# A change to a kernel

A Trainium2 kernel in raw Bass. Each change is traced through the code before it is run; then its result is given, and at the end why.

## The inputs

From the reference program:

~~~python
D_MODEL = 1024
BATCH = 1
SEQ = 256
DEPTH = 2
HEAD_DIM = 64
A_HEADS = 8
A_KV = 2
B_HEADS = 8
B_KV = 2
C_HEADS = 4
C_KV = 2
C_V_DIM = 2 * HEAD_DIM
WINDOW = 128
BLOCK = 128
GRID_W = 64
ROPE_THETA = 10000.0
NUM_BUCKETS = 32
MAX_DISTANCE = 128
N_BIAS_HEADS = B_HEADS + C_HEADS
D_FF = 2816
N_BRANCH = 3
BRANCH_WIDTH = 512
EPS = 1e-6
A_Q_W = A_HEADS * HEAD_DIM
A_KV_W = A_KV * HEAD_DIM
B_Q_W = B_HEADS * HEAD_DIM
B_KV_W = B_KV * HEAD_DIM
C_Q_W = C_HEADS * 2 * HEAD_DIM
C_K_W = C_KV * 2 * HEAD_DIM
C_V_W = C_KV * C_V_DIM
IN_SIZES = (A_Q_W, A_KV_W, A_KV_W, B_Q_W, B_KV_W, B_KV_W, C_Q_W, C_K_W, C_V_W, N_BRANCH * D_MODEL)
IN_COLS = sum(IN_SIZES)
CTX_LEN = 256
N_MIXERS = 2
N_FNET_LAYERS = (DEPTH + 1) // 2
N_RWKV_LAYERS = DEPTH // 2
N_VRES_LAYERS = N_RWKV_LAYERS - 1
FNET_GROUPS = 4
FNET_GROUP_DIM = D_MODEL // FNET_GROUPS
HEAD_SIZE = 64
N_HEADS = D_MODEL // HEAD_SIZE
D_DECAY_LORA = 64
D_AAA_LORA = 64
D_MV_LORA = 32
D_GATE_LORA = 128
N_DIRS = 2
def setup_inputs(seed=0):
    out = dict(first_inputs(seed))
    for name, value in second_inputs(seed + 1).items():
        if name != "x":
            out[name + "_2"] = value
    return out
def setup_inputs(seed=0):
    import zlib
    import numpy as np
    out = dict(_drawn_inputs(seed))
    spreads = {}
    factors = {'norm_ffn1': 3.62,
     'qnorm_a': 8.0,
     'knorm_a': 8.0,
     'sink_b': 33.778,
     'subln_c': 12.517,
     'norm_ffn2': 4.301,
     'ada_b_2': 4.118,
     'fnet_bo_2': 8.0,
     'rw_w1_2': 4.464,
     'rw_w2_2': 3.807,
     'rw_lnx_w_2': 3.604,
     'rw_lnx_b_2': 39.504}
    for name, (base, spread) in spreads.items():
        noise = np.random.default_rng([zlib.crc32(name.encode()), seed]).standard_normal(out[name].shape)
        drawn = base * np.exp(spread * noise) if base else spread * noise
        out[name] = __import__('jax').numpy.asarray(drawn.astype(out[name].dtype))
    for name, factor in factors.items():
        out[name] = (out[name] * factor).astype(out[name].dtype)
    return out
~~~

## The kernel

This version passes the check below. Parts that the changes do not touch are left out, as marked.

~~~python
import math
from contextlib import ExitStack
import numpy as np
import concourse.bass as bass
from concourse import mybir
F32 = mybir.dt.float32
F32R = mybir.dt.float32r
ALU = mybir.AluOpType
ACT = mybir.ActivationFunctionType
AX = mybir.AxisListType
P = 128
D = 1024
KT = D // P
# ... lines 14 to 30 left out
BIAS_HEADS = 12
BW = 3 * P
# ... lines 33 to 40 left out
        self.sem = sem
        self.count = 0
    def up(self):
        self.count += 1
        return self.sem, 1
# ... lines 46 to 51 left out
class Early:
    def __init__(self, program):
        p = self.p = program
        self.gain, self.dft = p.bias[:, 0:D], p.bias[:, D:D + 6 * SEQ].rearrange("p (k c) -> p k c", k=2)
        self.bias = p.bias[:, 2560:2560 + 3 * NB]
        self.hT = p.bias[:, 2560:4608].rearrange("p (k c) -> p k c", k=KT)
# ... lines 58 to 70 left out
    def up(self, name):
        return self.p.early[name].up()
    def on_act(self, act, n):
        p = self.p
        if n == 0:
            for t in range(TT):
                act.dma_start(p.resid[:, (2 + t) * D:(3 + t) * D], p.io["ctx"][t * P:(t + 1) * P]).then_inc(*p.consts_loaded.dma())
            act.dma_start(self.bias, p.io["ada_b"][0]).then_inc(*p.params_loaded.dma())
# ... lines 79 to 82 left out
        elif n == 2:
# ... lines 84 to 87 left out
        elif n == 3:
            self.wait(act, "ctx_meant", 1)
            act.activation(self.roots, self.sums, ACT.Sqrt).then_inc(*self.up("ctx_rooted"))
        elif n in (6, 7):
# ... lines 92 to 94 left out
            for k in range(KT):
                last = act.activation(self.hT[:, k, t * P:(t + 1) * P], p.psum[:, 6 + k // 4, (k % 4) * P:(k % 4 + 1) * P],
                                      ACT.Identity, bias=p.modcol[:, 0, 1, k:k + 1], scale=p.scol[:, 0, 1, k:k + 1])
            last.then_inc(*self.up("ctx_featured"))
    def on_pe(self, pe, n):
# ... lines 100 to 109 left out
        elif n in (6, 7):
# ... lines 111 to 119 left out
    def on_dve(self, dve, n):
        p = self.p
        if n == 2:
            dve.wait_ge(p.params_loaded.sem, self.params)
            dve.wait_ge(p.ve.sem, self.loaded)
            dve.tensor_tensor(self.mod_all, self.mod_all, self.bias, ALU.add).then_inc(*self.up("mod_added"))
        elif n == 3:
            self.wait(dve, "ctx_squared", 2)
            dve.tensor_scalar(self.sums, self.sums, 1.0 / D, EPS, ALU.mult, ALU.add).then_inc(*self.up("ctx_meant"))
        elif n in (4, 5):
# ... lines 130 to 142 left out
class Program:
    def __init__(self, nc, io, ctx):
        self.nc, self.io = nc, io
        self.ctx = ctx
        def sb(name, cols):
            return ctx.enter_context(nc.sbuf_tensor(name, [P, cols], F32))
# ... lines 149 to 155 left out
        self.bias = self.last.enter_context(nc.sbuf_tensor("bias", [P, BIAS_HEADS * BW], F32))
# ... lines 157 to 165 left out
        self.psum = ctx.enter_context(nc.psum_tensor("banks", [P, 8, NB], F32))
# ... lines 167 to 229 left out
    def scratch(self, *parts):
        self.stage.close()
        self.scratches += 1
        return [self.stage.enter_context(self.nc.sbuf_tensor(f"scratch{self.scratches}_{i}", [P, cols], dtype))
# ... lines 234 to 239 left out
    def meet(self, eng, before=None):
        waited = self.waited.setdefault(eng, {})
        for sem, count in self.so_far() if before is None else before:
# ... lines 243 to 247 left out
    def bank(self, b, n=1):
# ... lines 249 to 296 left out
    def to_features(self, xn, hT, n_tiles, scale, shift=None):
# ... lines 298 to 313 left out
        def _(dve):
            for g, (t, h) in enumerate(groups):
# ... lines 316 to 318 left out
                ins = nc.vector.tensor_tensor(out, src, bc(scale(t)[:, 4 * h:4 * h + 4], P), ALU.mult)
# ... lines 320 to 328 left out
        before = (self.ve.count, self.se.count, self.ge.count)
# ... lines 330 to 395 left out
    def seam(self, params, n):
# ... lines 397 to 435 left out
        def on_dve(dve, rest_half):
# ... lines 437 to 445 left out
            def low(t):
                for h in range(2):
                    wait(dve, self.parts_high, 2 * t + h + 1)
                    dve.tensor_tensor(part(self.h_lo, t, h), turned(t, h), part(self.h_hi, t, h).bitcast(F32), ALU.subtract)\
# ... lines 450 to 473 left out
    def ffn(self, stage, ada=None, inner=None):
# ... lines 475 to 502 left out
        def round_half(act, i):
            if i >= 4:
                act.wait_ge(*used(i - 4))
            elif free[i][1] is not None:
# ... lines 507 to 509 left out
        def rest_half(dve, i):
            dve.wait_ge(self.rounded.sem, round0 + i + 1)
            hi, lo = split[i % 4]
            dve.tensor_tensor(lo, source(i), hi.bitcast(F32), ALU.subtract).then_inc(*self.rest.up())
# ... lines 514 to 531 left out
            def up(n, i, t):
                hi, lo = split[i % 4]
                for j in range(2):
                    k = 2 * (i % 4) + j
                    at = k * SEQ + t * P
                    last = product(pe, self.psum[:, (n % 2) * 2 + t, :], h_hi[:, at:at + P], h_lo[:, at:at + P],
                                   hi[:, j * NB:(j + 1) * NB], lo[:, j * NB:(j + 1) * NB], k == 0, k == KT - 1)
                return last
# ... lines 540 to 622 left out
        def _(dve):
            def save(n):
                dve.wait_ge(self.turn_saved.sem, tsave0 + n + 1)
                out = hid_lo[:, 2 * n:2 * n + 2, :]
                nc.vector.tensor_tensor(out, self.psum[:, 4 + n % 2, :].rearrange("p (a b) -> p a b", a=2),
                                        hid_hi[:, 2 * n:2 * n + 2, :].bitcast(F32), ALU.subtract).then_inc(*self.hid_split.up())
# ... lines 629 to 656 left out
    def load_bias(self):
# ... lines 658 to 675 left out
        def _(pool):
# ... lines 677 to 679 left out
            pool.dma_start(self.bias[:, :].rearrange("p (h c) -> p h c", h=BIAS_HEADS), bass.AP(rows.tensor, 0, [[1, P], [NB, BIAS_HEADS], [1, BW]]))\
                .then_inc(*self.bias_moved.dma())
    def bias_pair(self, m):
        return self.bias[:, :].rearrange("p (h c) -> p h c", h=BIAS_HEADS)[:, 2 * m:2 * m + 2, :]
# ... lines 684 to 694 left out
    def place_bias(self):
        nc = self.nc
        bias = self.bias[:, :].rearrange("p (h c) -> p h c", h=BIAS_HEADS)
        @self.block.gpsimd
        def _(pool):
            win = bias[:, 0:8, :]
# ... lines 701 to 706 left out
    def mixer(self, layer, stage):
# ... lines 708 to 711 left out
        A = self.arena
# ... lines 713 to 721 left out
        bias = self.bias[:, :].rearrange("p (h c) -> p h c", h=BIAS_HEADS)
# ... lines 723 to 761 left out
        def evacuated(pe, start):
            if start in column_units:
                wait(pe, self.gated, column_order.index(column_units[start]) + 1)
            elif start in branch_units:
# ... lines 766 to 777 left out
        def _(pe):
# ... lines 779 to 851 left out
            def turn_keys(branch):
# ... lines 853 to 855 left out
                elif branch == "A":
# ... lines 857 to 953 left out
        def _(act):
            rounded = [0]
            def evacuate(start):
# ... lines 957 to 961 left out
                else:
# ... lines 963 to 965 left out
                    act.activation(gates[branch][:, :, s * NB:(s + 1) * NB], src, ACT.Tanh, scale=0.5)\
# ... lines 967 to 989 left out
            def exps(ph):
# ... lines 991 to 993 left out
                for i in range(8):
# ... lines 995 to 997 left out
                    act.activation(probs[:, i, :], src, ACT.Exp, bias=negm[:, i:i + 1],
                                   scale=0.125 if branch == "A" else 1.0, accum_out=den[:, i:i + 1]).then_inc(*self.expd.up())
                if branch == "B":
                    act.activation(snk, snk, ACT.Exp).then_inc(*self.sunk.up())
                if ph == 0:
                    wait(act, self.lam_ready, 1)
                    act.activation(lam2[:, 0:2], lam2[:, 0:2], ACT.Exp).then_inc(*self.sunk.up())
# ... lines 1005 to 1053 left out
        def _(dve):
# ... lines 1055 to 1069 left out
            def to(upto):
                while rest[0] < min(upto, N_HALVES):
# ... lines 1072 to 1076 left out
                    dve.tensor_tensor(lo, source(i), hi.bitcast(F32), ALU.subtract).then_inc(*self.rest.up())
                    rest[0] += 1
            def maxima(ph):
# ... lines 1080 to 1086 left out
                else:
                    if ph == 0 and layer == 0:
                        dve.wait_ge(self.ge.sem, bias_placed)
                    if branch == "B":
                        then(dve.scalar_tensor_tensor(out=probs, in0=self.psum[:, 4:8, :].rearrange("p b (m k) -> p (b m) k", m=2),
                                                      scalar=0.125, in1=bias[:, 0:8, w0:w0 + SEQ], op0=ALU.mult, op1=ALU.add))
                    else:
                        for h in range(2):
                            then(dve.scalar_tensor_tensor(
                                out=probs[:, 4 * h:4 * h + 4, :],
                                in0=self.psum[:, 4 + 2 * h:6 + 2 * h, :].rearrange("p b (m k) -> p (b m) k", m=2),
                                scalar=0.125, in1=bias[:, 8:12, w0:w0 + SEQ], op0=ALU.mult, op1=ALU.add))
# ... lines 1099 to 1106 left out
            def outputs(ph):
# ... lines 1108 to 1110 left out
                if ph == 0:
                    wait(dve, self.sunk, 1)
                    then(dve.tensor_tensor(lam[:, 0:1], lam2[:, 1:2], lam2[:, 0:1], ALU.subtract))
# ... lines 1114 to 1160 left out
            def low(n, place, dst, high, bank):
                to(place + 3)
                wait(dve, self.parts_high, 5 + n)
                dve.tensor_tensor(dst, self.psum[:, bank:bank + 2, :].rearrange("p b c -> p (b c)"), high.bitcast(F32),
                                  ALU.subtract).then_inc(*self.parts_low.up())
# ... lines 1166 to 1274 left out
    def fourier(self):
        nc, io, ve = self.nc, self.io, self.ve
        early = self.early_stage
        A = self.arena
# ... lines 1279 to 1342 left out
        def _(act):
# ... lines 1344 to 1352 left out
            def features(t):
                wait(act, self.features, t + 1)
                for k in range(KT):
                    last = act.activation(hx[:, k, t * P:(t + 1) * P], self.psum[:, 2 * t + k // 4, (k % 4) * P:(k % 4 + 1) * P],
                                          ACT.Identity, bias=self.modcol[:, 0, 0, k:k + 1], scale=self.scol[:, 0, 0, k:k + 1])
# ... lines 1358 to 1420 left out
    def experts(self, layer, lhs, ready, mix_gate, mix_bias, between=None):
        nc, io = self.nc, self.io
        S = 2 if layer == 0 else 1
# ... lines 1424 to 1427 left out
        A = self.arena
# ... lines 1429 to 1449 left out
        before = self.so_far()
        def wait(eng, name, n):
            eng.wait_ge(self.moe[name].sem, base[name] + n)
        def up(name):
            return self.moe[name].up()
# ... lines 1455 to 1606 left out
        def _(act):
            for t, (s, _) in enumerate(tile_of):
# ... lines 1609 to 1613 left out
                for k in range(KT):
                    last = act.activation(hT[:, k, t * P:(t + 1) * P], self.psum[:, 2 * t + k // 4, (k % 4) * P:(k % 4 + 1) * P],
                                          ACT.Identity, bias=self.modcol[:, 3, s, k:k + 1], scale=self.scol[:, 1, s, k:k + 1])
                last.then_inc(*up("featured"))
            wait(act, "less_max", 1)
            act.activation(aff, aff, ACT.Exp).then_inc(*up("expd"))
# ... lines 1620 to 1622 left out
            def save_gathered(g, m, bank):
                wait(act, "gathered", 4 * g + m + 1)
                for kk in range(2):
# ... lines 1626 to 1628 left out
                    for s in range(S):
                        last = act.activation(dst[:, s], src[:, s], ACT.Identity, bias=self.modcol[:, 3, s, k:k + 1],
                                              scale=self.scol[:, 1, s, k:k + 1])
# ... lines 1632 to 1643 left out
        def _(dve):
# ... lines 1645 to 1669 left out
            dve.tensor_tensor(aff, logits, bc(by_tile[0], NE), ALU.subtract).then_inc(*up("less_max"))
# ... lines 1671 to 1759 left out
    def rwkv_inputs(self, norms):
        nc, io, ve, se = self.nc, self.io, self.ve, self.se
        n_t, T4 = 4, 4 * P
        A = self.arena
# ... lines 1764 to 1769 left out
        self.masks = self.tiles(14592, 4, P)
# ... lines 1771 to 1799 left out
        def _(pe):
# ... lines 1801 to 1839 left out
            def free_for_k(t):
                if t < 2:
                    wait(pe, self.saved, t + 1)
                elif t == 2:
# ... lines 1844 to 1869 left out
        def _(act):
            def features(t, bank):
                wait(act, self.features, t + 1)
                for k in range(4 if t < 2 else 8):
                    s = t // 2
                    last = act.activation(hT[:, k, t * P:(t + 1) * P], self.psum[:, bank + k // 4, (k % 4) * P:(k % 4 + 1) * P], ACT.Identity,
                                          bias=self.modcol[:, 0, s, k:k + 1], scale=self.scol[:, 0, s, k:k + 1])
# ... lines 1877 to 1909 left out
        def _(dve):
# ... lines 1911 to 1914 left out
            def modulation(g, bank, end, bias, n):
                dve.wait_ge(self.chunks_used.sem, end)
                dve.tensor_tensor(mod[:, g, :], self.psum[:, bank, :], bias, ALU.add).then_inc(*mods["aff_ready"].up())
# ... lines 1918 to 1934 left out
            def sub(out, a, b):
                dve.tensor_tensor(out, a, b, ALU.subtract).then_inc(*ve.up())
            def neg(out, a):
                dve.tensor_scalar(out, a, -1.0, None, ALU.mult).then_inc(*ve.up())
            def shift_rows(q):
                ks = slice(2 * q, 2 * q + 2)
                if q < 2:
                    h = hT[:, ks, xs].rearrange("p k (r c) -> p k r c", c=64)
                    o = xx[:, ks, xs].rearrange("p k (r c) -> p k r c", c=64)
                    to, fr, edge = ((slice(1, 64), slice(0, 63), slice(0, 1)) if q == 0 else
                                    (slice(0, 63), slice(1, 64), slice(63, 64)))
                    sub(o[:, :, :, to], h[:, :, :, fr], h[:, :, :, to])
                    neg(o[:, :, :, edge], h[:, :, :, edge])
                else:
                    to, fr, edge = ((slice(64, 256), slice(0, 192), slice(0, 64)) if q == 2 else
                                    (slice(0, 192), slice(64, 256), slice(192, 256)))
                    sub(xx[:, ks, to], hT[:, ks, fr], hT[:, ks, to])
                    neg(xx[:, ks, edge], hT[:, ks, edge])
            def shift_context():
                for ks, to, fr, edge in ((slice(0, 4), slice(257, 512), slice(256, 511), slice(256, 257)),
                                         (slice(4, 8), slice(256, 511), slice(257, 512), slice(511, 512))):
                    sub(xx[:, ks, to], hT[:, ks, fr], hT[:, ks, to])
                    neg(xx[:, ks, edge], hT[:, ks, edge])
            def mixed(j, dst, n_cols, c):
                for k in (2 * c, 2 * c + 1):
                    last = dve.scalar_tensor_tensor(out=dst[:, k, 0:n_cols], in0=xx[:, k, 0:n_cols], scalar=mix[:, j, k:k + 1],
                                                    in1=hT[:, k, 0:n_cols], op0=ALU.mult, op1=ALU.add)
                last.then_inc(*mods["selected"].up())
            for n in (2, 3):
                mean(dve, n)
                norm(dve, n)
            modulation(0, 4, r0, bias0, 1)
            columns(0, 5, 1, 0)
            features(0, 6)
            features(1, 0)
            features_done(2)
            for q in range(4):
                shift_rows(q)
                settle()
                mixed(0, first, SEQ, q)
            wait(dve, self.parts_high, 4)
            shift_context()
            settle()
            for c in range(4):
                mixed(1, xj, T4, c)
            for c in range(4):
                dve.wait_ge(self.chunks_used.sem, r0 + c + 1)
                mixed(5, first, SEQ, c)
            dve.wait_ge(self.params_loaded.sem, params)
            modulation(2, 7, g0 + KT, bias2, 2)
            for c in range(4):
                wait(dve, self.te, c + 1)
                mixed(4, xj, T4, c)
            columns(2, 7, 2, 1)
            for c in range(4):
                wait(dve, self.te, 8 + c + 1)
                mixed(2, xj, T4, c)
            for c in range(4):
                dve.wait_ge(self.chunks_used.sem, k0 + c + 1)
                mixed(3, xj, T4, c)
            dve.wait_ge(self.params_loaded.sem, k_row)
            for t in range(n_t):
                wait(dve, self.saved, 2 + t + 1)
                for ins in (lambda: dve.tensor_tensor(sq, self.k[:, t, :], kk_row, ALU.mult),
                            lambda: dve.tensor_tensor(sq, sq, sq, ALU.mult),
                            lambda: dve.tensor_reduce(ss[:, 16 * t:16 * t + 16], sq.rearrange("p (a c) -> p a c", c=HD), AX.X, ALU.add)):
                    ins().then_inc(*ve.up())
                    settle()
            dve.tensor_scalar(ss, ss, 1e-12, None, ALU.add).then_inc(*mods["pos_turned"].up())
            dve.wait_ge(se.sem, base[se] + 1)
            dve.reciprocal(ss, rs).then_inc(*ve.up())
            settle()
            dve.tensor_scalar(self.rinv, ss.rearrange("p (t h) -> p t h", t=n_t), 0.5, None, ALU.mult).then_inc(*ve.up())
    def rwkv_scan(self):
        nc, io = self.nc, self.io
        A, ident = self.arena, self.ident
# ... lines 2011 to 2017 stand in the diff
        eye = compact[:, 16, :]
        at = [16320]
        def take(n):
            at[0] += n
            return A[:, at[0] - n:at[0]]
        def tiles(ap, n=4):
            return ap.rearrange("p (t c) -> p t c", t=n)
        def groups(ap):
            return ap.rearrange("p (g t c) -> p g t c", g=2, c=HD)
        th_w, th_a, Pinv, Pex, kd, KT = (take(U) for _ in range(6))
        Pin, rt = take(SEQ), take(SEQ)
        bb, t1, nk = (self.resid[:, 2048 + i * U:2048 + (i + 1) * U] for i in range(3))
        AT, BT, LakT = th_w, th_a, groups(Pex)
        rkr, bon = take(2 * P), self.resid[:, 3584:3840]
        a0 = at[0]
        At = [take(U) for _ in range(3)]
        W = take(U)
        AW = [A[:, a0 + n * U:a0 + (6 - n) * U].rearrange("p (n x) -> p n x", n=2)[:, :, 0:U].rearrange("p n (t c) -> p n t c", t=4)
              for n in range(3)]
        Kt, Bt, RT, Lr, Lab, X = ([take(n) for _ in range(2)] for n in (U, U, SEQ, U, U, U))
        Kt.append(A[:, self.MOD:self.MOD + U])
        Bt.append(A[:, self.MOD + U:self.MOD + 2 * U])
        Lr, Lab, X = ([groups(x) for x in y] for y in (Lr, Lab, X))
        ZT = take(2 * U).rearrange("p (c n t k) -> p c n t k", c=2, n=2, t=4)
        GW = take(2 * U).rearrange("p (h t c) -> p h t c", h=2, t=4)
        MT = take(U).rearrange("p (c t k) -> p c t k", c=2, t=4)
        HT = take(SEQ)
        S = tiles(take(7 * HD), 7)
        Sbd = tiles(take(4 * P), 4)
        kah = take(P)
        prow = [take(7 * P).rearrange("p (n c) -> p n c", n=7) for _ in range(2)]
        assert at[0] <= 33800, at[0]
        PC = self.small[:, 800:832].rearrange("p (u k) -> p u k", u=4)
        bs = self.small[:, 832:840].rearrange("p (d c) -> p d c", d=2)
        pairs, units = D // P, 2 * (D // P)
        def sem(name):
            return Signal(self.ctx.enter_context(nc.semaphore("wkv_" + name)))
        (w_logits, a_logits, sums_incl, sums_excl, sums_all, turned_a, turned_b, turned_k, turned_r, scored_ab, scored_kr,
         summed_lak, z_ready, dx_ready, gw_ready, mtkv_ready, ht_begun, ht_ready, stepped, y_ready) = map(sem, (
             "w_logits a_logits sums_incl sums_excl sums_all turned_a turned_b turned_k turned_r scored_ab scored_kr "
             "summed_lak z_ready dx_ready gw_ready mtkv_ready ht_begun ht_ready stepped y_ready").split())
        (w_added, a_added, kd_ready, b_ready, kt_ready, bt_ready, at_ready, rt_ready, x_begun, lak_masked, lr_masked,
         x_placed, ht_saved, state_ready, y_saved, bon_summed, bonus_added) = map(sem, (
             "w_added a_added kd_ready b_ready kt_ready bt_ready at_ready rt_ready x_begun lak_masked lr_masked "
             "x_placed ht_saved state_ready y_saved bon_summed bonus_added").split())
        (w_tanh, a_tanh, pinv_ready, pin_ready, pex_ready, pc_ready, a_saved, b_saved, k_saved, r_saved, lab_saved,
         lakv_saved, z_saved, gw_saved, mt_saved) = map(sem, (
             "w_tanh a_tanh pinv_ready pin_ready pex_ready pc_ready a_saved b_saved k_saved r_saved lab_saved "
             "lakv_saved z_saved gw_saved mt_saved").split())
        (ka_halved, t1_ready, nk_begun, nk_ready, rkr_ready, kk_added, bon_ready, eye_placed, state_spread) = map(sem, (
             "ka_halved t1_ready nk_begun nk_ready rkr_ready kk_added bon_ready eye_placed state_spread").split())
        rows_loaded = sem("even_rows_loaded"), sem("odd_rows_loaded")
        F, LB, BB, Y = (0, 1, 2), 3, 5, 7
        order = [[(t, c) for t in (2, 3, 0, 1) for c in (0, 1)], [(t, c) for t in (3, 2, 1, 0) for c in (1, 0)]]
        quads = [(h, c) for h in range(2) for c in range(2)]
        def half(n):
            return slice(HD * n, HD * n + HD)
        def cols(i):
            return slice(i * P, (i + 1) * P)
        def blk(t):
            return slice(t * HD, (t + 1) * HD)
        def spread(m):
            return m.unsqueeze(1).unsqueeze(1).to_broadcast([P, 2, 4, HD])
        def bank4(b):
            return tiles(self.psum[:, b, :])
        @self.block.tensor
        def _(pe):
            self.meet(pe, before)
            def logits(u):
                i, d = u // 2, u % 2
                if u == 1:
                    pe.wait_ge(pc_ready.sem, 1)
                elif u:
                    pe.wait_ge(lr_masked.sem, u - 1)
                for t in range(4):
                    for n, hid in enumerate((self.whid, self.ahid)):
                        rows = half(d ^ n)
                        last = pe.matmul(self.psum[:, F[n], cols(t)], hid[rows, cols(t)], self.lora2[rows, n, cols(i)],
                                         start=True, stop=True)
                        if t == 3:
                            last.then_inc(*(w_logits, a_logits)[n].up())
            def sums(u):
                d = u % 2
                pe.wait_ge(w_tanh.sem, u + 1)
# ... lines 2102 to 2108 stand in the diff
                last.then_inc(*sums_all.up())
            def turn(u, b):
                if b == 0:
                    pe.wait_ge(rt_ready.sem, u + 1)
                    if u < units - 1:
                        pe.wait_ge(pc_ready.sem, u + 2)
# ... lines 2115 to 2120 stand in the diff
                last.then_inc(*done.up())
            def scores_ab(u):
                d = u % 2
                pe.wait_ge(b_saved.sem, u + 1)
                for n, (lhs, rhs) in enumerate(((BT, AT), (AT, BT))):
                    for t in range(4):
                        for h, c in quads:
                            at_ = slice(t * P + c * HD, t * P + c * HD + HD)
                            last = pe.matmul(self.psum[half(c), F[h ^ c], n * 256 + t * HD:n * 256 + (t + 1) * HD],
                                             lhs[half(h), at_], rhs[half(h), at_], start=True, stop=True)
                last.then_inc(*scored_ab.up())
                pe.wait_ge(k_saved.sem, u + 1)
                for t in range(2):
                    last = pe.transpose(self.psum[:, F[2], cols(t)], rt[:, cols(t)], ident[:, :])
                last.then_inc(*turned_r.up())
            def scores_kr(u):
                d = u % 2
                pe.wait_ge(x_begun.sem, u + 1)
                pe.wait_ge(r_saved.sem, u + 1)
                for base, lhs, rhs, nt in ((0, KT, AT, 4), (256, KT, RT[d], 2), (384, BT, RT[d], 2)):
                    for t in range(nt):
                        for h, c in quads:
                            at_ = slice(t * P + c * HD, t * P + c * HD + HD)
                            last = pe.matmul(self.psum[half(c), F[h ^ c], base + t * HD:base + (t + 1) * HD],
                                             lhs[half(h), at_], rhs[half(h), at_], start=True, stop=True)
                last.then_inc(*scored_kr.up())
            def lak_values(u):
                i = u // 2
                pe.wait_ge(lak_masked.sem, u + 1)
                pe.wait_ge(r_saved.sem, u + 1)
                for t in range(4):
                    for h, c in quads:
                        last = pe.matmul(self.psum[half(c), F[2], t * P + h * HD:t * P + (h + 1) * HD],
                                         LakT[half(c), h ^ c, t, :], self.v[half(c), t, i * P + h * HD:i * P + (h + 1) * HD],
                                         start=True, stop=True)
                last.then_inc(*summed_lak.up())
            def z(u, n):
                d = u % 2
                if n == 1:
                    pe.wait_ge(x_begun.sem, u + 1)
                if 5 * u + n > 1:
                    pe.wait_ge(x_placed.sem, 5 * u + n - 1)
                for t in range(4):
                    for h, c in quads:
                        last = pe.matmul(self.psum[half(h ^ c), LB + c, blk(t)], Lab[d][half(c), h ^ c, t, :],
                                         X[d][half(c), h ^ c, t, :], start=True, stop=True)
                for t in range(4):
                    for h, c in quads:
                        last = pe.matmul(self.psum[half(h ^ c), LB + c, 256 + t * HD:256 + (t + 1) * HD],
                                         X[d][half(c), h ^ c, t, :], ident[half(c), half(c)], start=True, stop=True)
                last.then_inc(*z_ready.up())
            def dx(u, n):
                pe.wait_ge(z_saved.sem, 5 * u + n)
                for t in range(4):
                    for h, c in quads:
                        q = h ^ c
                        last = pe.matmul(self.psum[half(c), LB + q, blk(t)], ZT[half(q), c, 1, t, :], ZT[half(q), c, 0, t, :],
                                         start=True, stop=True)
                last.then_inc(*dx_ready.up())
            def gw(u):
                d = u % 2
                pe.wait_ge(x_placed.sem, 5 * u + 5)
                pe.wait_ge(lakv_saved.sem, u + 1)
                if u:
                    pe.wait_ge(state_ready.sem, 7 * u)
                for t in range(4):
                    for h, c in quads:
                        last = pe.matmul(self.psum[half(c), BB + h, cols(t)], X[d][half(c), h ^ c, t, :],
                                         AW[u % 3][half(c), :, t, h * HD:(h + 1) * HD], start=True, stop=True)
                last.then_inc(*gw_ready.up())
            def mtkv(u):
                i, n = u // 2, u % 3
                pe.wait_ge(gw_saved.sem, u + 1)
                for t in range(4):
# ... lines 2195 to 2211 left out
            def ht(u, c):
# ... lines 2213 to 2215 left out
                elif u:
# ... lines 2217 to 2249 left out
            for s in range(units + 4):
                g, f, l, b, e = (u if 0 <= u < units else None for u in (s, s - 1, s - 2, s - 3, s - 4))
# ... lines 2252 to 2273 left out
                if g is not None:
                    sums(g)
                if l is not None:
                    dx(l, 3)
                if b is not None:
                    step(b, 1)
                    y_inside(b)
                if l is not None:
                    z(l, 4)
                if b is not None:
                    step(b, 2)
                if f is not None:
                    turn(f, 0)
                    turn(f, 1)
                if l is not None:
                    dx(l, 4)
                if b is not None:
                    step(b, 3)
                if f is not None:
                    turn(f, 2)
                if l is not None:
                    z(l, 5)
                if b is not None:
                    step(b, 4)
                    y_state(b, 4)
                if f is not None:
                    scores_ab(f)
                if l is not None:
                    dx(l, 5)
                if b is not None:
                    step(b, 5)
                    y_state(b, 5)
                if f is not None:
                    scores_kr(f)
                if b is not None:
                    step(b, 6)
        @self.block.vector
        def _(dve):
            self.meet(dve, before)
            def row(i, n, t):
                return prow[i % 2][:, n, :].unsqueeze(1).to_broadcast([P, t, P])
            def add_offsets(u):
                i, d = u // 2, u % 2
                dve.wait_ge(rows_loaded[i % 2].sem, 16 * (i // 2 + 1))
                dve.wait_ge(w_logits.sem, u + 1)
                dve.tensor_tensor(tiles(th_w), bank4(F[0]), row(i, d, 4), ALU.add).then_inc(*w_added.up())
                dve.wait_ge(a_logits.sem, u + 1)
                dve.tensor_tensor(tiles(th_a), bank4(F[1]), row(i, 2 + d, 4), ALU.add).then_inc(*a_added.up())
            def masks(u):
                d = u % 2
                dve.wait_ge(scored_kr.sem, u + 1)
                dve.tensor_tensor(LakT, self.psum[:, F[0]:F[1] + 1, 0:256].rearrange("p g (t c) -> p g t c", t=4),
                                  spread(strict[d]), ALU.mult).then_inc(*lak_masked.up())
                dve.tensor_tensor(Lr[d], self.psum[:, F[0]:F[1] + 1, 256:512].rearrange("p g (t c) -> p g t c", t=4),
                                  spread(inclusive[d]), ALU.mult).then_inc(*lr_masked.up())
            def begin_x(u):
                d = u % 2
                dve.wait_ge(lab_saved.sem, u + 1)
                dve.wait_ge(eye_placed.sem, u + 1)
                dve.copy_predicated(X[d], spread(level[d][0].bitcast(mybir.dt.uint32)),
                                    self.psum[:, F[0]:F[1] + 1, 0:256].rearrange("p g (t c) -> p g t c", t=4))\
                    .then_inc(*x_begun.up())
            def place(u, n):
                d = u % 2
                dve.wait_ge(dx_ready.sem, 5 * u + n)
                dve.copy_predicated(X[d], spread(level[d][n].bitcast(mybir.dt.uint32)),
                                    self.psum[:, LB:LB + 2, 0:256].rearrange("p g (t c) -> p g t c", t=4))\
                    .then_inc(*x_placed.up())
            def keys(u):
                dve.wait_ge(a_tanh.sem, u + 1)
                dve.wait_ge(t1_ready.sem, u // 2 + 1)
                if u:
                    dve.wait_ge(bon_ready.sem, u)
                dve.scalar_tensor_tensor(out=kd, in0=th_a, scalar=-1.0, in1=t1, op0=ALU.add, op1=ALU.mult)\
                    .then_inc(*kd_ready.up())
# ... lines 2349 to 2354 stand in the diff
                if u >= 3:
                    dve.wait_ge(mtkv_ready.sem, u - 2)
                dve.tensor_tensor(Kt[u % 3], kd, Pinv, ALU.mult).then_inc(*kt_ready.up())
            def decay_b(u):
                dve.wait_ge(b_ready.sem, u + 1)
                dve.tensor_tensor(Bt[u % 3], bb, Pinv, ALU.mult).then_inc(*bt_ready.up())
            def decay_a(u):
                dve.wait_ge(pex_ready.sem, u + 1)
                dve.scalar_tensor_tensor(out=At[u % 3], in0=nk, scalar=-2.0, in1=Pex,
                                         op0=ALU.mult, op1=ALU.mult).then_inc(*at_ready.up())
            def decay_r(u):
                i = u // 2
                dve.wait_ge(pin_ready.sem, u + 1)
                if u:
                    dve.wait_ge(turned_r.sem, u)
                dve.tensor_tensor(tiles(rt, 2), tiles(Pin, 2), self.r[:, :, cols(i)], ALU.mult).then_inc(*rt_ready.up())
            def sum_bonus(u):
                i, d = u // 2, u % 2
                dve.wait_ge(bon_ready.sem, u + 1)
                dve.tensor_reduce(bs[:, d, :], bon.rearrange("p (a c) -> p a c", c=HD), AX.X, ALU.add)\
                    .then_inc(*bon_summed.up())
                if d == 1:
                    dve.wait_ge(bon_summed.sem, u + 1)
                    dve.tensor_tensor(self.bsum[:, :, 2 * i:2 * i + 2], bs[:, 0, :].rearrange("p (t h) -> p t h", t=2),
                                      bs[:, 1, :].rearrange("p (t h) -> p t h", t=2), ALU.add).then_inc(*bonus_added.up())
            def save_ht(u):
                dve.wait_ge(ht_ready.sem, u + 1)
                dve.tensor_tensor(HT, self.psum[:, Y, 256:512], RT[u % 2], ALU.add).then_inc(*ht_saved.up())
            def state(u, s):
                t, c = order[u % 2][s]
                if s == 0:
                    dve.wait_ge(mt_saved.sem, u + 1)
                else:
                    dve.wait_ge(stepped.sem, 6 * u + s)
                if s == 3 and u:
                    dve.wait_ge(state_spread.sem, 4 * u)
                dve.tensor_scalar(S[:, s, :], self.psum[:, BB + c, blk(t)], PC[:, u % 4, 2 * t + c:2 * t + c + 1], None, ALU.mult)\
                    .then_inc(*state_ready.up())
            def save_y(u):
                i, d = u // 2, u % 2
                dst = self.r[:, :, cols(i)]
                src = tiles(self.psum[:, Y, 0:256], 2)
                dve.wait_ge(y_ready.sem, u + 1)
                if d == 0:
                    dve.tensor_copy(dst, src).then_inc(*y_saved.up())
                else:
                    dve.wait_ge(y_saved.sem, u)
                    dve.tensor_tensor(dst, src, dst, ALU.add).then_inc(*y_saved.up())
            for s in range(units + 4):
                g, f, l, b, e = (u if 0 <= u < units else None for u in (s, s - 1, s - 2, s - 3, s - 4))
                if l is not None:
                    masks(l)
                if e is not None:
                    save_y(e)
                if l is not None:
                    place(l, 1)
                if g is not None:
                    add_offsets(g)
                if l is not None:
                    place(l, 2)
                if g is not None:
                    keys(g)
                if b is not None:
# ... lines 2418 to 2423 stand in the diff
                if b is not None:
                    state(b, 1)
                if g is not None:
                    decay_b(g)
                if b is not None:
                    state(b, 2)
                if g is not None:
                    decay_a(g)
                if l is not None:
                    place(l, 4)
                if b is not None:
                    state(b, 3)
                    state(b, 4)
                if f is not None:
                    begin_x(f)
                if l is not None:
                    place(l, 5)
                if b is not None:
                    state(b, 5)
                if g is not None:
                    decay_r(g)
                    sum_bonus(g)
                if b is not None:
                    state(b, 6)
        @self.block.scalar
        def _(act):
            self.meet(act, before)
            def load_rows(i):
                if i >= 2:
                    act.wait_ge(a_added.sem, 2 * i - 2)
                    act.wait_ge(rkr_ready.sem, i - 1)
                act.dma_start(prow[i % 2].rearrange("p n c -> p (n c)"), io["pair_rows"][i:i + 1, :].to_broadcast([P, 7 * P]))\
                    .then_inc(*rows_loaded[i % 2].dma())
            def copy(dst, src, ready, value, done):
                act.wait_ge(ready.sem, value)
                act.copy(dst, src).then_inc(*done.up())
            def tanhs(u):
                act.wait_ge(w_added.sem, u + 1)
                act.activation(th_w, th_w, ACT.Tanh, scale=0.5).then_inc(*w_tanh.up())
                act.wait_ge(a_added.sem, u + 1)
                act.activation(th_a, th_a, ACT.Tanh, scale=0.5).then_inc(*a_tanh.up())
            def decays(u):
                d = u % 2
                bias = [self.decay_bias[:, 3 * d + n:3 * d + n + 1] for n in range(3)]
# ... lines 2468 to 2478 stand in the diff
                if u >= 2:
                    act.wait_ge(ht_saved.sem, u - 1)
                copy(RT[u % 2], self.psum[:, F[2], 0:SEQ], turned_r, u + 1, r_saved)
            load_rows(0)
            load_rows(1)
            for s in range(units + 3):
                g, f, l, b = (u if 0 <= u < units else None for u in (s, s - 1, s - 2, s - 3))
                if l is not None:
                    save_z(l, 1)
                if b is not None:
                    copy(GW, self.psum[:, BB:BB + 2, :].rearrange("p h (t c) -> p h t c", t=4), gw_ready, b + 1, gw_saved)
                if g is not None:
                    tanhs(g)
                if l is not None:
                    save_z(l, 2)
                    copy(W, self.psum[:, F[2], :], summed_lak, l + 1, lakv_saved)
                if b is not None:
                    copy(MT, self.psum[:, BB:BB + 2, 256:512].rearrange("p c (t k) -> p c t k", t=4), mtkv_ready, b + 1, mt_saved)
                if l is not None:
                    save_z(l, 3)
                if g is not None:
                    decays(g)
                    if g % 2 == 0 and 2 <= g < units - 2:
                        load_rows(g // 2 + 1)
                if l is not None:
                    save_z(l, 4)
                if f is not None:
                    copy(AT, self.psum[:, F[0], :], turned_a, f + 1, a_saved)
                    if f < units - 1:
                        act.wait_ge(b_ready.sem, f + 2)
                    copy(BT, self.psum[:, F[1], :], turned_b, f + 1, b_saved)
                    copy(KT, self.psum[:, F[2], :], turned_k, f + 1, k_saved)
                if l is not None:
                    save_z(l, 5)
                if f is not None:
                    copy(Lab[f % 2], self.psum[:, F[0]:F[1] + 1, 256:512].rearrange("p g (t c) -> p g t c", t=4),
                         scored_ab, f + 1, lab_saved)
                    save_r(f)
        @self.block.gpsimd
        def _(pool):
            self.meet(pool, before)
            def row(i, n, t):
                return prow[i % 2][:, n, :].unsqueeze(1).to_broadcast([P, t, P])
            def pair_keys(i):
                pool.wait_ge(rows_loaded[i % 2].sem, 16 * (i // 2 + 1))
                if i:
                    pool.wait_ge(t1_ready.sem, i)
                pool.tensor_scalar(kah, prow[i % 2][:, 5, :], 0.5, None, ALU.mult).then_inc(*ka_halved.up())
                pool.wait_ge(ka_halved.sem, i + 1)
                if i:
                    pool.wait_ge(kd_ready.sem, 2 * i)
                pool.tensor_tensor(tiles(t1), self.k[:, :, cols(i)], kah.unsqueeze(1).to_broadcast([P, 4, P]), ALU.mult)\
                    .then_inc(*t1_ready.up())
            def pair_directions(i):
                if i:
                    pool.wait_ge(at_ready.sem, 2 * i)
                pool.tensor_tensor(tiles(nk), self.k[:, :, cols(i)], row(i, 4, 4), ALU.mult).then_inc(*nk_begun.up())
                pool.wait_ge(nk_begun.sem, i + 1)
                v = nk.rearrange("p (t h c) -> p t h c", t=4, h=2)
                pool.tensor_tensor(v, v, bc(self.rinv[:, :, 2 * i:2 * i + 2], HD), ALU.mult).then_inc(*nk_ready.up())
            def pair_bonus(i):
                if i:
                    pool.wait_ge(bon_ready.sem, 2 * i)
                pool.tensor_tensor(tiles(rkr, 2), self.r[:, :, cols(i)], row(i, 6, 2), ALU.mult).then_inc(*rkr_ready.up())
            def place_eye(u):
                if u >= 2:
                    pool.wait_ge(gw_ready.sem, u - 1)
                pool.tensor_copy(X[u % 2], spread(eye)).then_inc(*eye_placed.up())
            def add_keys(u):
                pool.wait_ge(kd_ready.sem, u + 1)
                pool.tensor_tensor(tiles(kd), tiles(kd), self.k[:, :, cols(u // 2)], ALU.add).then_inc(*kk_added.up())
                pool.wait_ge(kk_added.sem, u + 1)
                pool.wait_ge(rkr_ready.sem, u // 2 + 1)
                if u:
                    pool.wait_ge(bon_summed.sem, u)
# ... lines 2554 to 2564 left out
            for s in range(units + 3):
                g, f, b = (u if 0 <= u < units else None for u in (s, s - 1, s - 3))
                then = g // 2 + 1 if g is not None and g % 2 and g < units - 1 else None
# ... lines 2568 to 2585 left out
    def rwkv_output(self):
# ... lines 2587 to 2590 left out
        bias = self.arena[:, 24844:25356]
# ... lines 2592 to 2595 left out
        before = self.so_far()
# ... lines 2597 to 2604 left out
        def up(name):
            return mods[name].up()
# ... lines 2607 to 2644 left out
        def _(act):
            self.meet(act, before)
            act.dma_start(bias, io["ada_b"][1][:, NB:2 * NB]).then_inc(*self.params_loaded.dma())
# ... lines 2648 to 2671 left out
        def _(dve):
# ... lines 2673 to 2676 left out
            for t in range(TT):
# ... lines 2678 to 2680 left out
                dve.tensor_tensor(heads(yt), heads(yt), bc(mu[t], HD), ALU.subtract).then_inc(*up("meant"))
# ... lines 2682 to 2684 left out
                if t == 0:
                    dve.wait_ge(self.params_loaded.sem, loaded)
                    dve.wait_ge(self.chunks_used.sem, a0 + KT)
                    dve.tensor_tensor(mod[:, 1, :], self.psum[:, 4, :], bias, ALU.add).then_inc(*up("aff_ready"))
# ... lines 2689 to 2851 left out
    for before in (s, HD - 1 - s):
# ... lines 2853 to 2874 left out
~~~

## The check

Each version is built for the chip and then run in the instruction-level simulator with its race detector on. The run must end, and the outputs must be finite and agree with the reference within bounds. A version can fail by a data race, a semaphore race, a deadlock, NaN or inf, wrong values, a read of memory that it has not written, or a refusal by the build. The simulator fills memory that was never written with NaN and refuses most reads of bytes that still belong to an earlier tile. The race detector takes semaphore waits and drains, with what follows from them, as order. Queue order serves between TensorE's matmuls and transposes, except in the row-tile case below; on another engine it does not order a compute instruction's write after an earlier compute instruction's read, whatever the distance. It also counts as data races, when nothing orders them, two engines on one PSUM bank and 32-partition quadrant, reads included; two matmuls from different row tiles of one tiling mode into one bank and quadrant; and two Pool instructions in which different Q7 cores both read or both write the same 16 partitions, the cores being counted from each operand's start partition. A wait on an engine's compute instruction covers its earlier compute instructions. Most reads of SBUF or PSUM bytes last written under another tensor's name are refused, padding included.

## Change 1, to the kernel above

~~~diff
--- before.py
+++ after.py
@@ -2011,7 +2011,7 @@
         CS = -math.exp(-0.5)
         before = self.so_far()
         U = 4 * P
-        incl_sum, excl_sum = (self.masks[:, 0, :], self.masks[:, 2, :]), (self.masks[:, 1, :], self.masks[:, 3, :])
+        incl_sum = self.masks[:, 0, :], self.masks[:, 2, :]
         compact = self.masks2
         level = [[compact[:, 6 * d + n, :] for n in range(6)] for d in range(2)]
         strict, inclusive = [compact[:, 12 + d, :] for d in range(2)], [compact[:, 14 + d, :] for d in range(2)]
@@ -2102,7 +2102,6 @@
                 if u >= 2:
                     pe.wait_ge(lakv_saved.sem, u - 1)
                 pe.matmul(self.psum[:, F[2], :], incl_sum[d], th_w, start=True, stop=True).then_inc(*sums_incl.up())
-                pe.matmul(self.psum[:, F[0], :], excl_sum[d], th_w, start=True, stop=True).then_inc(*sums_excl.up())
                 pe.wait_ge(a_added.sem, u + 1)
                 for t in range(4):
                     last = pe.matmul(self.psum[:, F[1], 2 * t:2 * t + 2], th_w[:, cols(t)], self.halves, start=True, stop=True)
@@ -2115,6 +2114,8 @@
                     else:
                         pe.wait_ge(lr_masked.sem, u)
                         pe.wait_ge(lakv_saved.sem, u)
+                elif b == 2 and u < units - 1:
+                    pe.wait_ge(sums_excl.sem, u + 2)
                 src, done = ((At, turned_a), (Bt, turned_b), (Kt, turned_k))[b]
                 for t in range(4):
                     last = pe.transpose(self.psum[:, F[b], cols(t)], src[u % 3][:, cols(t)], ident[:, :])
@@ -2349,6 +2350,9 @@
                 dve.wait_ge(nk_ready.sem, u // 2 + 1)
                 dve.scalar_tensor_tensor(out=bb, in0=th_a, scalar=1.0, in1=nk, op0=ALU.add, op1=ALU.mult)\
                     .then_inc(*b_ready.up())
+            def exclude(u):
+                dve.wait_ge(pin_ready.sem, u + 1)
+                dve.tensor_tensor(Pex, self.psum[:, F[2], :], th_w, ALU.subtract).then_inc(*sums_excl.up())
             def decay_k(u):
                 dve.wait_ge(kk_added.sem, u + 1)
                 dve.wait_ge(pinv_ready.sem, u + 1)
@@ -2418,6 +2422,7 @@
                     state(b, 0)
                     save_ht(b)
                 if g is not None:
+                    exclude(g)
                     decay_k(g)
                 if l is not None:
                     place(l, 3)
@@ -2468,11 +2473,11 @@
                 act.wait_ge(sums_incl.sem, u + 1)
                 act.activation(Pinv, self.psum[:, F[2], :], ACT.Exp, bias=bias[1], scale=-0.5 * CS).then_inc(*pinv_ready.up())
                 act.activation(Pin, self.psum[:, F[2], 0:SEQ], ACT.Exp, bias=bias[0], scale=0.5 * CS).then_inc(*pin_ready.up())
-                act.wait_ge(sums_excl.sem, u + 1)
-                act.activation(Pex, self.psum[:, F[0], :], ACT.Exp, bias=bias[2], scale=0.5 * CS).then_inc(*pex_ready.up())
                 act.wait_ge(sums_all.sem, u + 1)
                 act.activation(PC[:, u % 4, :], self.psum[:, F[1], 0:8], ACT.Exp, bias=self.decay_bias[:, 6:7], scale=0.5 * CS)\
                     .then_inc(*pc_ready.up())
+                act.wait_ge(sums_excl.sem, u + 1)
+                act.activation(Pex, Pex, ACT.Exp, bias=bias[2], scale=0.5 * CS).then_inc(*pex_ready.up())
             def save_z(u, n):
                 copy(ZT.rearrange("p c n t k -> p c (n t k)"), self.psum[:, LB:LB + 2, :], z_ready, 5 * u + n, z_saved)
             def save_r(u):
~~~

### Trace

1. Hunks in order.
 - `excl_sum` is dropped; `incl_sum` keeps masks 0 and 2.
 - `sums` loses the matmul into bank F[0] that incremented `sums_excl`.
 - `turn` gains, for b == 2, `pe.wait_ge(sums_excl.sem, u + 2)`.
 - New DVE `exclude(u)`: waits `pin_ready`, reads F[2] and `th_w`, writes `Pex`, increments `sums_excl`.
 - It is issued before `decay_k(g)`.
 - ACT `decays`: the PC activation moves ahead of `Pex`, which becomes in place after `sums_excl`.

2. Values. Both old sums used the same `th_w` and scale 0.5*CS. An exclusive sum is the inclusive one less its own row, provided the masks differ by the identity. The mask contents are left out; the names and equal scales agree with that. `bias[2]` stays with the exclusive sum. `th_w` is still the tanh output then, and fp32 cancellation is small.

3. Operands. `Pex` and `th_w` are `take(U)`, 512 columns; `self.psum[:, F[2], :]` is 512 columns. One PSUM input and one SBUF input on VectorE, fp32 SBUF output: legal.

4. Is F[2] ready and free of ACT in `exclude(u)`? Pinv and then Pin read F[2] after `sums_incl` u+1; `pin_ready` u+1 covers Pinv too. The ACT reads that follow are PC from F[1] and `Pex` from SBUF. No two engines meet in F[2] here.

5. Who next writes F[2]? At s=1, g=1, f=0: `turn(0, 2)` waits `sums_excl` 2, which is `exclude(1)`. Middle s=8: f=7 waits 9, `exclude(8)`. At s=16, f=15 skips the wait, with no g left. At s=0 no turn runs; the next writer is `sums(1)`, waiting `w_tanh` 2. ACT's `tanhs(1)` comes after `decays(0)`, which waited `sums_excl` 1. That orders it. `lak_values(l)` at s=2 comes after these too, and precedes `sums(2)`, which waits `lakv_saved` 1.

6. Does `pc_ready`, now earlier than `Pex`, uncover something? `logits(1)` waits `pc_ready` 1 and writes F[0] and F[1]. `Pex` no longer reads F[0]; `add_offsets(0)` reads are covered by ACT's waits on `w_added` and `a_added`; PC's read of F[1] is covered directly. `turn(u, 0)` with `pc_ready` u+2 holds for the same reasons.

7. `th_w` after `exclude` reads it. `AT` is `th_w`. ACT's copy into AT follows `act.wait_ge(sums_excl.sem, u + 1)` of the same trip, so the read is over. At s=0 there is no AT copy; `add_offsets(1)` on DVE overwrites `th_w`, and queue order would not serve. Between them `decay_a(0)` waits `pex_ready` 1, whose ACT instruction followed `sums_excl` 1. Ordered.

8. `Pex` is also `LakT`. `exclude(2)` writes it at s=2 after `masks(0)` wrote it and `lak_values(0)` read it. `pin_ready` 3 follows `sums_incl` 3, from `sums(2)`, which waited `lakv_saved` 1; ACT's W copy had waited `summed_lak` 1, which lies after `lak_masked` 1. Both accesses are closed, and the pattern repeats at s=8 (`lakv_saved` 7) and s=15.

9. Is `decay_a(g-1)`'s read of `Pex` ordered before `exclude(g)`? At g=1: `pin_ready` 2 needs `w_tanh` 2, hence `w_added` 2 from `add_offsets(1)`, later on DVE than `decay_a(0)`; waiting on it covers earlier DVE work. Larger g has the same chain. The later `masks(l)` write over `Pex` comes after `scored_kr`, behind `x_begun` from `begin_x`, which follows `decay_a` of that trip.

10. In-place ACT: it reads what `exclude(u)` wrote after `sums_excl` u+1, and `decay_a` waits `pex_ready` u+1. No DVE access to `Pex` falls between.

11. Can the new waits form a cycle? DVE reaches `exclude(g)` after `place(l, 2)`, `keys(g)`, `state(b, 0)` and `save_ht(b)`. `decay_k` right behind it already waited `pinv_ready`, and Pin follows Pinv with no wait between. ACT reaches `decays(g)` after `save_z(l, 3)`, whose `z(l, 3)` needs `place(l, 2)`, already issued. ACT's PC needs `sums_all`, whose `a_added` came from `add_offsets(g)`. ACT then waits for `exclude(g)`, which needs only Pin. PE's `turn(f, 2)` needs `exclude(g)`, which depends on `sums(g)` earlier on PE. At s=0 the chain is sums, Pinv, Pin, exclude, Pex, with nothing circular. PE lines 2252 to 2273 are left out but unchanged.

12. Counts on `sums_excl`: one DVE increment per unit, 16 in all; waits reach 16 at u=15 (ACT) and u=14 (`turn`). A single engine increments it, so no semaphore race. Left-out lines might name `excl_sum`; nothing printed does.

13. Weighing: no fault was found. The riskiest access is `exclude`'s read of F[2] against `turn(f, 2)`, closed by `pe.wait_ge(sums_excl.sem, u + 2)`; next is the s=0 overwrite of `th_w`, closed by `dve.wait_ge(pex_ready.sem, u + 1)`. The forecast is a pass.

Verdict before the run: it passes the check (chance of passing: 90 in 100).

### Result

The version passed the check. It also gave the right result on a Trainium2 chip.

## Why change 1 passed

A near version failed with a data race:

~~~text
PsumBankConflict: PSUM bank conflict (core 0): DVE READ(banks) and the earlier Activation READ(banks) both use PSUM bank 2, partitions 0-31, and nothing orders them: the earlier instruction is Activation instruction #1020 and engine DVE is only synchronized with Activation instructions through #1018.
Prior Instruction I-22404 : ACT Activation out=[dt.float32@scratch7_0_set+19392:[[35600, 128], [1, 256]]] in=[dt.float32@banks_set+1024:[[4096, 128], [1, 256]], dt.float32@scratch7_0_set+16194:[[35600, 128], [1, 1]], -0.3032653298563167, 0] func=ActivationFunctionType.Exp  update:S[wkv_pin_ready]++1
[cut]
~~~

From that version to this one:

~~~diff
--- before.py
+++ after.py
@@ -2115,4 +2115,6 @@
                         pe.wait_ge(lr_masked.sem, u)
                         pe.wait_ge(lakv_saved.sem, u)
+                elif b == 2 and u < units - 1:
+                    pe.wait_ge(sums_excl.sem, u + 2)
                 src, done = ((At, turned_a), (Bt, turned_b), (Kt, turned_k))[b]
                 for t in range(4):
@@ -2350,5 +2352,5 @@
                     .then_inc(*b_ready.up())
             def exclude(u):
-                dve.wait_ge(sums_incl.sem, u + 1)
+                dve.wait_ge(pin_ready.sem, u + 1)
                 dve.tensor_tensor(Pex, self.psum[:, F[2], :], th_w, ALU.subtract).then_inc(*sums_excl.up())
             def decay_k(u):
@@ -2472,9 +2474,9 @@
                 act.activation(Pinv, self.psum[:, F[2], :], ACT.Exp, bias=bias[1], scale=-0.5 * CS).then_inc(*pinv_ready.up())
                 act.activation(Pin, self.psum[:, F[2], 0:SEQ], ACT.Exp, bias=bias[0], scale=0.5 * CS).then_inc(*pin_ready.up())
-                act.wait_ge(sums_excl.sem, u + 1)
-                act.activation(Pex, Pex, ACT.Exp, bias=bias[2], scale=0.5 * CS).then_inc(*pex_ready.up())
                 act.wait_ge(sums_all.sem, u + 1)
                 act.activation(PC[:, u % 4, :], self.psum[:, F[1], 0:8], ACT.Exp, bias=self.decay_bias[:, 6:7], scale=0.5 * CS)\
                     .then_inc(*pc_ready.up())
+                act.wait_ge(sums_excl.sem, u + 1)
+                act.activation(Pex, Pex, ACT.Exp, bias=bias[2], scale=0.5 * CS).then_inc(*pex_ready.up())
             def save_z(u, n):
                 copy(ZT.rearrange("p c n t k -> p c (n t k)"), self.psum[:, LB:LB + 2, :], z_ready, 5 * u + n, z_saved)
~~~

`exclude(u)` puts a DVE read on `F[2]`, bank 2, which ACT also reads for `Pinv` and `Pin`. The message and the stated check count two engines on one bank and quadrant as a conflict, reads included, and the Trainium skill's PSUM page agrees. The order comes from `dve.wait_ge(pin_ready.sem, u + 1)`: Pin is ACT's last read of bank 2 in `decays`, and a wait on it covers Pinv.

The near version waited on `sums_incl`, which only shows that PE had written the bank. Its message names an ACT Exp at `banks_set+1024` (2 × 512, bank 2), 256 columns, updating `wkv_pin_ready`, so the Pin activation, #1020, while DVE was synchronized only through #1018.

Moving PC ahead of `Pex` opens a second place. `pc_ready` used to follow ACT's wait on `sums_excl`, so `turn`'s wait on it also covered `exclude`. Now it does not, and `pe.wait_ge(sums_excl.sem, u + 2)` keeps `turn(f, 2)` off bank 2 until `exclude(g)` has read it. A version with the move but without that wait was not run.

The values hold if the masks differ by the identity; their contents are not printed, but the result agrees.

The trace in hindsight. Step 4 decided it: `pin_ready` covers both ACT reads of bank 2, the pair in the near version's message. Step 5 closes the PE writer. Step 11 has one false claim: "`exclude(g)`, which needs only Pin". On the DVE queue it also stands behind `state(b, 0)` and `save_ht(b)`, so it needs `mt_saved` b+1 and `ht_ready` b+1; the same step names both calls but never follows `ht_ready`. Part of `ht` and its place in the PE loop are left out, so the absence of a cycle was partly assumed; the run settles it. Step 2 rested on unprinted mask contents and on a guess that cancellation is small, and the right values settle both for this test. Step 5 took the place of `lak_values` from left-out lines.

To carry over. When a second engine starts reading a PSUM bank and quadrant that another engine is already reading, order it after the last of those reads (a wait on that read or on a later compute instruction of the same engine serves), not just after the write. When a signal is moved ahead of an instruction, check which waits on it had also covered what that instruction waited for.
